# A change to a kernel

A Trainium2 kernel in Tile for eight cores. Each change is traced through the code before it is run; then its result is given, and at the end why.

## The inputs

From the reference program:

~~~python
D_MODEL = 1024
BATCH = 1
SEQ = 1024
DEPTH = 2
N_META = 16
BLK = 128
PAD_LEAD = BLK - N_META
D_MIX = 2 * D_MODEL
N_MIXERS = 4
D_GROUP = D_MIX // N_MIXERS
HEAD_DIM = 64
N_HG = D_GROUP // HEAD_DIM
FOX_HEADS = N_HG
MLA_HEADS = N_HG
MLA_NOPE = HEAD_DIM
MLA_ROPE = 32
MLA_V = HEAD_DIM
MLA_Q_RANK = D_MODEL // 4
MLA_KV_RANK = D_MODEL // 8
DSA_HEADS = N_HG
DSA_KV = 2
IDX_HEADS = 8
IDX_DIM = 64
TOPK_MAX = 256
SWA_HEADS = N_HG
SWA_KV = 2
WINDOW = 128
REL_BUCKETS = 32
REL_MAX_DIST = 128
ROPE_BASE = 10000.0
LN_EPS = 1e-5
RMS_EPS = 1e-6
NEG = -1e30
ALPHA = (2 * DEPTH) ** 0.25
BETA = (8 * DEPTH) ** -0.25
VALUE_COLS = ('a_v', 'c_v', 'd_v')
D_IN = sum(s for _, s in IN_COLS)
kernel_name = 'hymba_fox_mla_dsa_swa_deepnorm'
_drawn_inputs = setup_float32
def setup_float32(seed: int = 0) -> dict:
    key = jax.random.key(0)
    ks = jax.random.split(key, 16)
    f32 = jnp.float32
    col_scale = jnp.asarray(np.concatenate(
        [np.full((s,), BETA if name in VALUE_COLS else 1.0, dtype=np.float32) for name, s in IN_COLS]))
    ukv_scale = jnp.concatenate([jnp.ones((MLA_HEADS, MLA_NOPE), f32),
                                 jnp.full((MLA_HEADS, MLA_V), BETA, f32)], axis=-1).reshape(-1)
    return {
        'x': jax.random.normal(ks[0], (BATCH, SEQ, D_MODEL), f32),
        'meta_tokens': jax.random.normal(ks[1], (N_META, D_MODEL), f32),
        'ln0_g': 1.0 + 0.02 * jax.random.normal(ks[2], (D_MODEL,), f32),
        'ln0_b': 0.02 * jax.random.normal(ks[3], (D_MODEL,), f32),
        'rel_bias': 0.5 * jax.random.normal(ks[4], (REL_BUCKETS, DSA_HEADS + SWA_HEADS), f32),
        'w_in': jax.random.normal(ks[5], (DEPTH, D_MODEL, D_IN), f32) * D_MODEL ** -0.5 * col_scale,
        'b_f': 1.0 + 0.1 * jax.random.normal(ks[6], (DEPTH, FOX_HEADS), f32),
        'mla_gq': 1.0 + 0.02 * jax.random.normal(ks[7], (DEPTH, MLA_Q_RANK), f32),
        'mla_gkv': 1.0 + 0.02 * jax.random.normal(ks[8], (DEPTH, MLA_KV_RANK), f32),
        'w_uq': jax.random.normal(ks[9], (DEPTH, MLA_Q_RANK, MLA_HEADS * (MLA_NOPE + MLA_ROPE)), f32) * MLA_Q_RANK ** -0.5,
        'w_ukv': jax.random.normal(ks[10], (DEPTH, MLA_KV_RANK, MLA_HEADS * (MLA_NOPE + MLA_V)), f32) * MLA_KV_RANK ** -0.5 * ukv_scale,
        'sinks': 0.5 * jax.random.normal(ks[11], (DEPTH, SWA_HEADS), f32),
        'w_out': jax.random.normal(ks[12], (DEPTH, D_MIX, D_MODEL), f32) * D_MIX ** -0.5 * BETA,
        'ln_g': 1.0 + 0.02 * jax.random.normal(ks[13], (DEPTH, D_MODEL), f32),
        'ln_b': 0.02 * jax.random.normal(ks[14], (DEPTH, D_MODEL), f32),
    }
def setup_float32(seed=0):
    import zlib
    import numpy as np
    out = dict(_drawn_inputs(seed))
    spreads = {}
    factors = {'meta_tokens': 8.0,
     'ln0_g': 2.778,
     'ln0_b': 2.973,
     'rel_bias': 8.0,
     'b_f': 8.0,
     'mla_gq': 8.0,
     'mla_gkv': 8.0,
     'w_uq': 6.925,
     'w_ukv': 4.798,
     'sinks': 8.0}
    for name, (base, spread) in spreads.items():
        noise = np.random.default_rng([zlib.crc32(name.encode()), seed]).standard_normal(out[name].shape)
        drawn = base * np.exp(spread * noise) if base else spread * noise
        out[name] = __import__('jax').numpy.asarray(drawn.astype(out[name].dtype))
    for name, factor in factors.items():
        out[name] = (out[name] * factor).astype(out[name].dtype)
    return out
def setup_inputs():
    return {k: jnp.asarray(v).astype(jnp.bfloat16) for k, v in setup_float32(0).items()}
~~~

## The kernel

This version passes the check below. Parts that the changes do not touch are left out, as marked.

~~~python
import math
from contextlib import ExitStack, nullcontext
import numpy as np
import ml_dtypes
import concourse.bass as bass
import concourse.tile as tile
from concourse import mybir
from concourse.kernels.custom_comms.mesh import tile_mesh_allgather_device, tile_mesh_alltoall_device
F32 = mybir.dt.float32
F16 = mybir.dt.float16
BF = mybir.dt.bfloat16
ALU = mybir.AluOpType
ACT = mybir.ActivationFunctionType
AX = mybir.AxisListType.X
GROUPS = [list(range(8))]
NB = 8
TOKS = 130
BIG = 1.0e30
MS = 256.0
NB1 = 7
NB2 = 7
ZR = 1.125
TKR = 5
DLY = {"a": 2, "d": 4, "b": 3, "c": 4}
O_AQ, O_AK, O_AV, O_AF, O_AG = 0, 512, 1024, 1536, 1544
O_BCQ, O_BCKV, O_BKR, O_BG = 2056, 2312, 2440, 2472
O_CQ, O_CK, O_CV, O_CIQ, O_CIK, O_CIW, O_CG = 2984, 3496, 3624, 3752, 4264, 4328, 4336
O_DQ, O_DK, O_DV, O_DG = 4848, 5360, 5488, 5616
def input_shard_spec():
    s8 = ("core_a", "core_b", "hbm")
    return {
        "x": (None, s8, None),
        "meta_tokens": (s8, None),
        "w_uq": (None, None, s8),
        "w_ukv": (None, None, s8),
        "sinks": (None, s8),
        "b_f": (None, s8),
    }
def _bucket(d):
    n = np.maximum(d, 0)
    nf = np.maximum(n, 1).astype(np.float32)
    large = 16 + (np.log(nf / np.float32(16)) / np.float32(math.log(8.0)) * np.float32(16)).astype(np.int32)
    return np.where(n < 16, n, np.minimum(large, 31))
def _tables():
# ... lines 45 to 53 left out
    dist = x - 127
    oh = (_bucket(dist)[None, :] == np.arange(32)[:, None]).astype(np.float32)
    ohc = oh.copy()
    ohc[31, :] -= 1.0
    ohc[:, dist < 0] = 0.0
    ohd = oh.copy()
    ohd[:, (dist < 0) | (dist >= 128)] = 0.0
    t["ohcd"] = np.concatenate([ohc, ohd], axis=1).astype(ml_dtypes.bfloat16)
# ... lines 62 to 68 left out
    t["rope"] = np.concatenate([c, c, s, s], 0)
    y = np.arange(2048) - 1024
    t["idxm"] = np.where(y[None, :] > i[:, None], -BIG, -(y[None, :] + 1024.0) * 1e-30).astype(np.float32)
    t["idxmeta"] = np.broadcast_to((4000.0 - np.arange(16)) * 1e-30, (128, 16)).astype(np.float32).copy()
    t["iota8"] = np.broadcast_to(np.arange(8, dtype=np.float32), (128, 8)).copy()
    return t
def kernel(tc: tile.TileContext, ins: dict, outs: list) -> None:
    nc = tc.nc
    pid = nc.sync.partition_id()
    ctx = ExitStack()
    tabs = {k: nc.inline_tensor(v, name="tab_" + k) for k, v in _tables().items()}
    hank = nc.dram_tensor("hankel_rows", [2, 384], F16)
    with ctx:
        cp = ctx.enter_context(tc.tile_pool(name="const", bufs=1))
        wp = ctx.enter_context(tc.tile_pool(name="weights", bufs=1))
        ap_ = ctx.enter_context(tc.tile_pool(name="acts", bufs=1))
        kp = ctx.enter_context(tc.tile_pool(name="work", bufs=1))
        sp = ctx.enter_context(tc.tile_pool(name="small", bufs=2))
        ps = ctx.enter_context(tc.psum_pool(name="pss", bufs=1))
        _body(tc, nc, pid, ins, outs, tabs, hank, cp, wp, ap_, kp, sp, ps)
def weave(*gens):
    live = [[g, n] for g, n in gens]
    while live:
        for e in list(live):
            for _ in range(e[1]):
                try:
                    next(e[0])
                except StopIteration:
                    live.remove(e)
                    break
class PE:
    def __init__(self, eng):
        self.eng = eng
        self.last = None
    def __getattr__(self, k):
        return getattr(self.eng, k)
    def matmul(self, *a, **kw):
        r = self.eng.matmul(*a, **kw)
        self.last = r.ins
        return r
def wgen(*gens):
    live = [[g, n] for g, n in gens]
    while live:
        for e in list(live):
            for _ in range(e[1]):
                try:
                    next(e[0])
                except StopIteration:
                    live.remove(e)
                    break
                yield
def run(g):
    for _ in g:
        pass
def _body(tc, nc, pid, ins, outs, tabs, hank, cp, wp, apool, kp, sp, ps):
    V, S, G, T, Q = nc.vector, nc.scalar, nc.gpsimd, nc.tensor, nc.sync
    def bank(tag):
        return ps.tile([128, 512], F32, name=tag, tag=tag, bufs={"sm": 3, "p1": 2, "p2": 3}[tag])
    def sm():
        return bank("sm")
    def ctile(name, shape, dt):
        return cp.tile(shape, dt, name=name, tag=name)
    x_sb = kp.tile([128, 1024], BF, name="x_sb", tag="rl", bufs=2)
    xm_sb = kp.tile([2, 1024], BF, name="xm_sb", tag="rl", bufs=2)
    Q.dma_start(out=x_sb[:], in_=ins["x"][0, :, :])
    Q.dma_start(out=xm_sb[:], in_=ins["meta_tokens"][:, :])
    S.preload_act_table_set("natural_log_exp_and_others")
    def inv_sqrt(dst, src, t):
        S.activation(dst, src, ACT.Ln)
        S.activation(dst, dst, ACT.Exp, scale=-0.5)
        V.scalar_tensor_tensor(t, src, -0.5, dst, op0=ALU.mult, op1=ALU.mult)
        V.tensor_tensor(t, t, dst, op=ALU.mult)
        V.scalar_tensor_tensor(dst, t, 1.5, dst, op0=ALU.add, op1=ALU.mult)
    C = {}
    def load_const(k, dt):
        shp = list(tabs[k].shape)
        tag = {"ohcd": "of", "dmask": "rec"}.get(k)
        C[k] = kp.tile(shp, dt, name="c_" + k, tag=tag, bufs=2 if tag == "rec" else 1) if tag else ctile("c_" + k, shp, dt)
        Q.dma_start(out=C[k][:], in_=tabs[k][:, :])
    def wtile(name, shape, dt=BF):
        return wp.tile(shape, dt, name=name, tag=name)
    def load_early(l):
        w3 = ins["w_in"][l, :, :].rearrange("(k p) n -> p k n", p=128)
        W = {"w3": w3}
        W["WL"] = WL = kp.tile([128, 8, 416], BF, name="WL", tag="PT", bufs=2)
        W["WI"] = WI = kp.tile([128, 8, 584], BF, name="WI", tag="PT", bufs=2)
        Q.dma_start(out=WL[:], in_=w3[:, :, O_BCQ : O_BCQ + 416])
        Q.dma_start(out=WI[:], in_=w3[:, :, O_CIQ : O_CIQ + 584])
        return W
    load_const("eye32", F32)
    W = load_early(0)
    vraw = ctile("vraw", [54, 128], BF)
    rows = {}
    r0 = 0
    def vec_rows(key, src, n):
        nonlocal r0
        S.dma_start(out=vraw[r0 : r0 + n, :], in_=src)
        rows[key] = r0
        r0 += n
    vec_rows("ln0_g", ins["ln0_g"][:].rearrange("(c p) -> c p", p=128), 8)
    vec_rows("ln0_b", ins["ln0_b"][:].rearrange("(c p) -> c p", p=128), 8)
    for l in range(2):
        vec_rows(("ln_g", l), ins["ln_g"][l, :].rearrange("(c p) -> c p", p=128), 8)
        vec_rows(("ln_b", l), ins["ln_b"][l, :].rearrange("(c p) -> c p", p=128), 8)
        vec_rows(("gq", l), ins["mla_gq"][l, :].rearrange("(c p) -> c p", p=128), 2)
        vec_rows(("gkv", l), ins["mla_gkv"][l, :].rearrange("(c p) -> c p", p=128), 1)
    H = apool.tile([128, 8, TOKS], F32, name="H", tag="H")
    xh = apool.tile([128, 8, TOKS], F16, name="xh", tag="xh")
    xl = apool.tile([128, 8, TOKS], F16, name="xl", tag="xl")
    def split(hi, lo, src):
        S.copy(hi, src)
        V.tensor_tensor(lo, src, hi, op=ALU.subtract)
    rope_own = ctile("rope_own", [32, 2, TOKS], F32)
    for h in range(2):
        Q.dma_start(out=rope_own[:, h, 0:128], in_=tabs["rope"][32 * h : 32 * h + 32, bass.ds(pid * 128, 128)])
        Q.dma_start(out=rope_own[:, h, 128:130], in_=tabs["rope"][32 * h : 32 * h + 32, bass.ds(pid * 2 + 1024, 2)])
    for k, dt in [("eye16", F16), ("eyeb", BF), ("flip16", F16), ("causT", BF), ("utri", F32), ("iota8", F32)]:
        load_const(k, dt)
    ones32 = ctile("ones32", [128, 128], F32)
    G.memset(ones32[:], 1.0)
    vecs = ctile("vecs", [128, 54], F32)
    vraw32 = kp.tile([54, 128], F32, name="vraw32", tag="rec", bufs=2)
    def vcol(key, c=0):
        r = rows[key] + c
        return vecs[:, r : r + 1]
    xn = kp.tile([128, 1024], F32, name="xn", tag="sc")
    xnm = kp.tile([2, 1024], F32, name="xnm", tag="tmp")
    for src, dst, n in ((x_sb, xn, 128), (xm_sb, xnm, 2)):
        st = sp.tile([128, 2, 6], F32, name="st", tag="st")
        for h in range(2):
            V.bn_stats(st[0:n, h, :], src[0:n, 512 * h : 512 * h + 512])
        mv = sp.tile([128, 2], F32, name="mv", tag="mv")
        V.bn_aggr(mv[0:n, :], st[0:n, :, :])
        rs = sp.tile([128, 4], F32, name="rs", tag="rs")
        V.tensor_scalar(rs[0:n, 0:1], mv[0:n, 1:2], 1e-5, None, op0=ALU.add)
        inv_sqrt(rs[0:n, 1:2], rs[0:n, 0:1], rs[0:n, 2:3])
        if n == 128:
            V.tensor_scalar(dst[0:n, :], src[0:n, :], mv[0:n, 0:1], rs[0:n, 1:2], op0=ALU.subtract, op1=ALU.mult)
        else:
            V.scalar_tensor_tensor(rs[0:n, 3:4], mv[0:n, 0:1], -1.0, rs[0:n, 1:2], op0=ALU.mult, op1=ALU.mult)
            S.activation(dst[0:n, :], src[0:n, :], ACT.Identity, scale=rs[0:n, 1:2], bias=rs[0:n, 3:4])
    V.tensor_copy(vraw32[:], vraw[:])
    pt = sm()
    T.transpose(pt[:, 0:54], vraw32[:], C["eye32"][0:54, 0:54])
    V.tensor_copy(vecs[:], pt[:, 0:54])
    for c in range(8):
        p0 = bank("p2" if c % 2 else "sm")
        T.transpose(p0[:, 0:128], xn[:, 128 * c : 128 * c + 128], C["eye32"][:])
        T.transpose(p0[:, 128:130], xnm[:, 128 * c : 128 * c + 128], C["eye32"][0:2, 0:2])
        if c % 2:
            S.activation(H[:, c, :], p0[:, 0:TOKS], ACT.Identity, scale=vcol("ln0_g", c), bias=vcol("ln0_b", c))
        else:
            V.tensor_scalar(H[:, c, :], p0[:, 0:TOKS], vcol("ln0_g", c), vcol("ln0_b", c), op0=ALU.mult, op1=ALU.add)
    for h in range(2):
        split(xh[:, 4 * h : 4 * h + 4, :], xl[:, 4 * h : 4 * h + 4, :], H[:, 4 * h : 4 * h + 4, :])
    E = dict(locals())
    def setup2():
        idxm = ctile("idxm", [128, 1040], F32)
        Q.dma_start(out=idxm[:, 0:1024], in_=tabs["idxm"][:, bass.ds(1024 - pid * 128, 1024)])
        Q.dma_start(out=idxm[:, 1024:1040], in_=tabs["idxmeta"][:, :])
        for k, dt in [("rope", F32), ("ohcd", BF), ("dmask", F32)]:
            load_const(k, dt)
        relb = ctile("relb", [32, 2], BF)
        Q.dma_start(out=relb[:, 0:1], in_=ins["rel_bias"][:, bass.ds(pid, 1)])
        Q.dma_start(out=relb[:, 1:2], in_=ins["rel_bias"][:, bass.ds(pid + 8, 1)])
        sraw = ctile("sraw", [1, 4], BF)
        Q.dma_start(out=sraw[:, 0:2], in_=ins["sinks"][:, :].rearrange("l o -> o l"))
        Q.dma_start(out=sraw[:, 2:4], in_=ins["b_f"][:, :].rearrange("l o -> o l"))
        QK = {}
        for nm in ("Qa", "Ka", "Qc", "Kc", "Qd", "Kd", "QB1", "QB2", "KB1", "KB2", "QB31", "KB31", "KBP1"):
            QK[nm] = apool.tile([128, 1040], F16, name=nm, tag=nm)
            r = 96 if nm[1] == "B" and nm != "QB31" and nm != "KB31" else 64
            if nm not in ("QB1", "KB1"):
                G.memset(QK[nm][r:128, :], 0.0)
            if nm == "Qa":
                G.memset(QK["Qa"][64:66, :], 1.0)
            r = {"Ka": 96, "Kc": 64, "Kd": 64, "KB2": 96}.get(nm)
            if r is not None:
                G.memset(QK[nm][r : r + 2, :], MS)
        QK["VX"] = apool.tile([128, 9, 3, 128], F16, name="VX", tag="VX")
        G.memset(QK["VX"][:, :, :, 64:128], 1.0)
        for nm in ("VB", "VBl"):
            QK[nm] = apool.tile([128, 9, 128], F16, name=nm, tag=nm)
# ... lines 252 to 262 left out
        hrow = kp.tile([1, 2, 384], F16, name="hrow", tag="rec", bufs=2)
# ... lines 264 to 267 left out
        T.matmul(p0[0:1, 0:384], lhsT=relb[:, 1:2], rhs=C["ohcd"][:, 384:768], start=True, stop=True)
        V.tensor_tensor(hrow[:, 1, :], p0[0:1, 0:384], C["dmask"][:], op=ALU.add)
        Q.dma_start(out=hank[:, :].rearrange("(o a) b -> o a b", o=1), in_=hrow[:])
        HK, HM, HMM = [], [], []
# ... lines 272 to 284 left out
        p0 = sm()
        T.matmul(p0[:, 0:4], lhsT=ones32[0:1, :], rhs=sraw32[:], start=True, stop=True)
        V.tensor_copy(sbc[:], p0[:, 0:4])
        E.update(HK=HK, HM=HM, HMM=HMM, sbc=sbc)
        yield
    E["setup2"] = setup2()
    for l in range(2):
        _layer(tc, nc, pid, ins, outs, l, E, W)
        if l == 0:
            W = E["W_next"]
def _layer(tc, nc, pid, ins, outs, l, E, W):
    V, S, G, T, Q = nc.vector, nc.scalar, nc.gpsimd, PE(nc.tensor), nc.sync
    cp, wp, apool, kp, sp, ps = (E[k] for k in ("cp", "wp", "apool", "kp", "sp", "ps"))
    bank, sm, split, vcol, C, wtile = (E[k] for k in ("bank", "sm", "split", "vcol", "C", "wtile"))
    eye16, eyeb, flip, causT = (C[k] for k in ("eye16", "eyeb", "flip16", "causT"))
    flipm = flip[0:16, 112:128]
    H, xh, xl, ones32, inv_sqrt, rope_own = (E[k] for k in ("H", "xh", "xl", "ones32", "inv_sqrt", "rope_own"))
    first = l == 0
    w3, WL, WI = W["w3"], W["WL"], W["WI"]
    def gather(dst, src, stream):
        tile_mesh_allgather_device(tc, dst, src, "R p f -> S p R f", replica_groups=GROUPS, stream=stream)
    XA = apool.tile([128, 8, 8, TOKS], F16, name="XA", tag="XA")
    gather(XA[:].rearrange("p r c t -> p r (c t)"), xh[:].rearrange("p c t -> p (c t)"), "x")
    WX = wtile("WX", [128, 8, 128])
    with nullcontext() if first else tc.issue_after(E["wx_after"]):
        V.tensor_copy(WX[:, :, 0:64], WI[:, :, 512:576])
        V.tensor_copy(WX[:, :, 64:96], WL[:, :, 384:416])
        V.tensor_scalar(WX[:, :, 96:112], WL[:, :, 400:416], -1.0, None, op0=ALU.mult)
        V.tensor_copy(WX[:, :, 112:128], WL[:, :, 384:400])
    def load_mid(l_):
        w = ins["w_in"][l_, :, :].rearrange("(k p) n -> p k n", p=128)
        WH = wtile("WH", [128, 8, 6 * 64])
        WV = wtile("WV", [128, 8, 193])
        grp = (pid // 4) * 64
        Q.dma_start(out=WH[:, :, 0:64], in_=w[:, :, bass.ds(pid * 64 + O_AQ, 64)])
        Q.dma_start(out=WH[:, :, 64:128], in_=w[:, :, bass.ds(pid * 64 + O_AK, 64)])
        Q.dma_start(out=WV[:, :, 0:64], in_=w[:, :, bass.ds(pid * 64 + O_AV, 64)])
        Q.dma_start(out=WV[:, :, 64:128], in_=w[:, :, bass.ds(grp + O_CV, 64)])
        Q.dma_start(out=WV[:, :, 128:192], in_=w[:, :, bass.ds(grp + O_DV, 64)])
        Q.dma_start(out=WV[:, :, 192:193], in_=w[:, :, bass.ds(pid + O_AF, 1)])
        Q.dma_start(out=WH[:, :, 256:320], in_=w[:, :, bass.ds(pid * 64 + O_DQ, 64)])
        Q.dma_start(out=WH[:, :, 320:384], in_=w[:, :, bass.ds(grp + O_DK, 64)])
        Q.dma_start(out=WH[:, :, 128:192], in_=w[:, :, bass.ds(pid * 64 + O_CQ, 64)])
        Q.dma_start(out=WH[:, :, 192:256], in_=w[:, :, bass.ds(grp + O_CK, 64)])
        UQ = wtile("UQ", [128, 2, 128])
        Q.dma_start(out=UQ[:, :, 0:96], in_=ins["w_uq"][l_, :, :].rearrange("(k p) n -> p k n", p=128))
        UKV = wtile("UKV", [128, 192])
        Q.dma_start(out=UKV[:, 64:192], in_=ins["w_ukv"][l_, :, :])
        return {"WH": WH, "WV": WV, "UQ": UQ, "UKV": UKV}
    def load_wg(l_):
        w = ins["w_in"][l_, :, :].rearrange("(k p) n -> p k n", p=128)
        WG = []
        for i, (o1, o2) in enumerate(((O_AG, O_BG), (O_CG, O_DG))):
            t = wp.tile([128, 8, 8, 2, 64], BF, name="WG", tag="wbig", bufs=2)
            G.tensor_copy(t[:, :, 0, :, 0:1], PLB[:, 5, 0:16].rearrange("p (a b c) -> p a b c", b=2, c=1))
            for k in range(8):
                for u, o in ((0, o1), (1, o2)):
                    Q.dma_start(out=t[:, k, :, u, :], in_=w[:, k, o : o + 512].rearrange("p (r d) -> p r d", d=64))
            WG.append(t)
        return WG
    if first:
        next(E["setup2"])
        W.update(load_mid(0))
    WH, WV, UQ, UKV = (W[k] for k in ("WH", "WV", "UQ", "UKV"))
    QK = E["QK"]
    idxm, c256, sinkv = E["idxm"], E["c256"], E["sinkv"]
    def own(lhs, M, lo=True, tag="sm"):
        p = bank(tag)
        n = 16 if lo else 8
        for i in range(n):
            T.matmul(p[0:M, 0:TOKS], lhsT=lhs(i % 8), rhs=(xh if i < 8 else xl)[:, i % 8, :], start=(i == 0), stop=(i == n - 1))
        return p
    PLI = kp.tile([128, 2, TOKS], F16, name="PLI", tag="PLI")
    p = own(lambda k: WX[:, k, :], 128)
    S.copy(PLI[0:64, 0, :], p[0:64, 0:TOKS])
    S.copy(PLI[64:128, 0, :], p[0:64, 0:TOKS])
    V.tensor_tensor(PLI[0:64, 1, :], p[0:64, 0:TOKS], PLI[0:64, 0, :], op=ALU.subtract)
    t1 = kp.tile([128, TOKS], F32, name="kr1", tag="nr", bufs=2)
    t2 = kp.tile([128, TOKS], F32, name="kr2", tag="nr", bufs=2)
    V.tensor_tensor(t1[0:32, :], p[64:96, 0:TOKS], rope_own[:, 0, :], op=ALU.mult)
    V.tensor_tensor(t2[0:32, :], p[96:128, 0:TOKS], rope_own[:, 1, :], op=ALU.mult)
    V.tensor_tensor(t1[0:32, :], t1[0:32, :], t2[0:32, :], op=ALU.add)
    V.tensor_copy(PLI[64:96, 1, :], t1[0:32, :])
    V.tensor_tensor(PLI[96:128, 1, :], t1[0:32, :], PLI[64:96, 1, :], op=ALU.subtract)
    PAI = apool.tile([128, 8, 2, TOKS], F16, name="PAI", tag="PAI")
    gather(PAI[:].rearrange("p r c t -> p r (c t)"), PLI[:].rearrange("p c t -> p (c t)"), "i")
    IQ = kp.tile([128, 8, 128], F16, name="IQ", tag="IQ")
    for g in range(4):
        p = own(lambda k: WI[:, k, 128 * g : 128 + 128 * g], 128, first, "p2")
        for hh in range(2):
            h = 2 * g + hh
            src = p[64 * hh : 64 * hh + 64, 0:128]
            S.copy(IQ[0:64, h, :], src)
            V.tensor_tensor(IQ[64:128, h, :], src, IQ[0:64, h, :], op=ALU.subtract)
# ... lines 379 to 381 left out
    iw = sp.tile([128, 8], F32, name="iw", tag="iw")
    V.tensor_copy(iw[:], p[:, 0:8])
    PLB = kp.tile([128, 6, TOKS], F16, name="PLB", tag="PL")
    PAB = apool.tile([128, 8, 6, TOKS], F16, name="PAB", tag="PA")
    def latents():
        raws = []
        for c in range(3):
            p = own(lambda k: WL[:, k, 128 * c : 128 * c + 128], 128)
            raw = kp.tile([128, TOKS], F32, name="raw", tag="raw", bufs=3)
# ... lines 391 to 393 left out
        for chunks, dim, scl, gk, base in (((0, 1), 256.0, 96.0, "gq", 0), ((2,), 128.0, 1.0, "gkv", 4)):
            pss = bank("p1")
            for c in chunks:
                sq = kp.tile([128, TOKS], F32, name="sq", tag="sq", bufs=2)
# ... lines 398 to 400 left out
            ms = kp.tile([128, TOKS], F32, name="ms", tag="ms", bufs=2)
            V.tensor_scalar(ms[:], pss[:, 0:TOKS], scl / dim, scl * 1e-6, op0=ALU.mult, op1=ALU.add)
            rstd = kp.tile([128, TOKS], F32, name="rstd", tag="rstd", bufs=2)
            nt = kp.tile([128, TOKS], F32, name="nt", tag="sq", bufs=2)
            inv_sqrt(rstd[:], ms[:], nt[:])
            for c in chunks:
                nr = kp.tile([128, TOKS], F32, name="nr", tag="nr", bufs=2)
# ... lines 408 to 419 left out
    WG = []
    def setup():
        if first:
            next(E["setup2"])
            yield
    def fullcols(A, c, j):
        if j < 2:
            return A[:, 4 * j : 4 * j + 4, c, 0:128]
        return A[:, :, c, 128:130]
    def dcols(j):
        return slice(512 * j, 512 * j + 512) if j < 2 else slice(1024, 1040)
    sc = kp.tile([128, 1040], F32, name="sc", tag="sc")
    def scoring():
        for h in range(8):
            rl = kp.tile([128, 1040], F32, name="rl", tag="rl", bufs=2)
            for j in range(3):
                n = 512 if j < 2 else 16
                o = bank("p2")
                T.matmul(o[:, 0:n], lhsT=IQ[:, h, :], rhs=fullcols(PAI, 0, j), start=True, stop=not first)
                if first:
                    T.matmul(o[:, 0:n], lhsT=IQ[0:64, h, :], rhs=fullcols(PAI[0:64], 1, j), start=False, stop=True)
                S.activation(rl[:, dcols(j)], o[:, 0:n], ACT.Relu)
            V.scalar_tensor_tensor(sc[:], rl[:], iw[:, h : h + 1], (idxm if h == 0 else sc)[:], op0=ALU.mult, op1=ALU.add)
            yield
# ... lines 444 to 446 left out
    VX = QK["VX"]
    Vt = {"a": VX[:, :, 0, :], "c": VX[:, :, 1, :], "d": VX[:, :, 2, :]}
    def proj(nm):
        i = "acd".index(nm)
        for j in range(3):
            p = bank("sm")
            n = 512 if j < 2 else 16
            for k in range(8):
                T.matmul(p[:, 0:n], lhsT=WH[:, k, 128 * i : 128 * i + 128], rhs=fullcols(XA, k, j), start=(k == 0), stop=(k == 7))
            S.mul(Qt[nm][0:64, dcols(j)], p[0:64, 0:n], 0.125)
            S.copy(Kt[nm][0:64, dcols(j)], p[64:128, 0:n])
            yield
    fl = sp.tile([128, 9], F32, name="fl", tag="fl")
    XM = kp.tile([128, 8, 16], F16, name="XM", tag="XM")
    PM2 = kp.tile([128, 2, 16], F16, name="PM2", tag="PM2")
    def tokblk(A, c, b):
        if b < 8:
            return A[:, b, c, 0:128]
        return XM[:, c, :] if A is XA else PM2[:, c - 4, :]
    def projv():
        V.memset(fl[:], 0.0)
        V.tensor_copy(XM[:].rearrange("p c (r t) -> p r c t", t=2), XA[:, :, :, 128:130])
        for b0 in range(0, 9, 2):
            p = bank("sm")
            nb = min(2, 9 - b0)
            M = 128 if b0 < 8 else 16
# ... lines 473 to 481 left out
    def rows_from_cols(cols, dst, row, meta, delay):
        pair = sp.tile([128, 9, 2], F16, name="pair", tag="pair")
# ... lines 484 to 487 left out
        after = T.last
# ... lines 489 to 500 left out
    def fox():
        V.tensor_scalar(fl[:], fl[:], E["sbc"][:, 2 + l : 3 + l], None, op0=ALU.add)
        ab = sp.tile([128, 9], F32, name="ab", tag="ab")
# ... lines 504 to 506 left out
        lf = sp.tile([128, 9], F32, name="lf", tag="lf")
# ... lines 508 to 515 left out
        tot = sp.tile([128, 9], F32, name="tot", tag="tot")
        V.tensor_copy(tot[:], pcs[:, 16:25])
        inc = sp.tile([128, 9], F32, name="inc", tag="inc")
        V.tensor_tensor_scan(inc[:], ones32[:, 0:9], tot[:], 0.0, op0=ALU.mult, op1=ALU.add)
        ncs = sp.tile([128, 9], F32, name="ncs", tag="ncs")
        V.tensor_tensor(ncs[:], tot[:], inc[:], op=ALU.subtract)
        V.tensor_tensor(ncs[:], ncs[:], pcs[:, 0:9], op=ALU.subtract)
        ncs2 = sp.tile([128, 9], F32, name="ncs2", tag="ncs2")
# ... lines 524 to 527 left out
    def projb():
        for j in range(3):
# ... lines 530 to 537 left out
            r1 = kp.tile([64, 512], F32, name="r1", tag="rec", bufs=2)
            r2 = kp.tile([64, 512], F32, name="r2", tag="of")
# ... lines 540 to 553 left out
            def pcols(r0):
                if j < 2:
                    return PAI[r0 : r0 + 32, 4 * j : 4 * j + 4, 1, 0:128]
                return PAI[r0 : r0 + 32, :, 1, 128:130]
            def ocols(t, r0):
                return t[r0 : r0 + 32, d].rearrange("p (r t) -> p r t", r=4 if j < 2 else 8)
# ... lines 560 to 566 left out
        for b0, nb in ((0, 4), (4, 4), (8, 1)):
            p = sm()
            M = 128 if b0 < 8 else 16
# ... lines 570 to 577 left out
    MA = []
    def topk():
        bs = sp.tile([128, 16], F32, name="bs", tag="bs")
        mx8 = sp.tile([128, 8], F32, name="mx8", tag="mx8")
        V.max(mx8[:], sc[:])
        tmp = kp.tile([128, 1040], F32, name="tmp", tag="tmp")
# ... lines 584 to 591 left out
        y = kp.tile([128, 1040], F16, name="y", tag="IQ")
        ge = kp.tile([128, 1040], F16, name="ge", tag="ge")
        V.tensor_scalar(tmp[:], sc[:], bs[:, 3:4], bs[:, 3:4], op0=ALU.max, op1=ALU.subtract)
        V.tensor_scalar(y[:], tmp[:], bs[:, 6:7], None, op0=ALU.mult)
        def count(mid, step):
            cnt = sp.tile([128, 2], F32, name="cnt", tag="cnt")
            S.activation(ge[:], y[:], ACT.Sign, bias=mid[:], accum_out=cnt[:, 0:1])
            S.activation(cnt[:, 1:2], cnt[:, 0:1], ACT.Sign, bias=E["c529"][:])
            nm_ = sp.tile([128, 1], F32, name="mid", tag="mid")
            S.activation(nm_[:], cnt[:, 1:2], ACT.Identity, scale=-0.5 * step, bias=mid[:])
            return nm_
        mid = sp.tile([128, 1], F32, name="mid", tag="mid")
# ... lines 604 to 610 left out
        mid = sp.tile([128, 1], F32, name="mid", tag="mid")
# ... lines 612 to 616 left out
        lo_ = sp.tile([128, 1], F32, name="lo_", tag="lo_")
        hi_ = sp.tile([128, 1], F32, name="hi_", tag="hi_")
# ... lines 619 to 621 left out
        cnt = sp.tile([128, 2], F32, name="cnt", tag="cnt")
        gb = kp.tile([128, 1040], BF, name="gb", tag="IQ")
# ... lines 624 to 627 left out
        oh = sp.tile([128, 8], F32, name="oh", tag="oh")
# ... lines 629 to 636 left out
        msk = kp.tile([128, 1040], BF, name="msk", tag="PL")
        V.tensor_scalar(msk[:], sc[:], lo_[:], -BIG, op0=ALU.is_lt, op1=ALU.mult)
        MA.append(apool.tile([128, 8, 1040], BF, name="MA", tag="XA"))
        gather(MA[0][:], msk[:], "m")
        yield
    SG = [kp.tile([128, 8, TOKS], F32, name="SG0", tag="SG0"), kp.tile([128, 8, TOKS], F16, name="SG1", tag="SG1")]
    RG = ((0, 3), (3, 6), (6, 8))
    def gates():
        for hf in range(2):
            n = 16 if hf == 0 and first else 8
            for r0, r1 in RG:
# ... lines 648 to 657 left out
                th = kp.tile([128, 3 * TOKS], F32, name="th", tag="th")
# ... lines 659 to 665 left out
    OTX = []
    def alloc_ot():
        t = apool.tile([128, 6, 8, TOKS], F16, name="OTX", tag="PA")
        OTX.append(t)
        o1 = t[:, 0:ns].rearrange("p s r t -> p (s r t)").rearrange("p (r s t) -> p r s t", r=8, s=ns)
        m1 = t[:, 2 : 2 + ns].rearrange("p s r t -> p (s r t)").rearrange("p (r s t) -> p r s t", r=8, s=ns)
        o2, m2 = t[:, 4:5].rearrange("p s r t -> p r s t"), t[:, 5:6].rearrange("p s r t -> p r s t")
        if first:
            G.memset(o1[0:64, :, 1, :], 0.0)
        else:
            G.memset(o1[:, :, :, 128:130], 0.0)
            G.memset(o2[:, :, :, 128:130], 0.0)
        return o1, m1, o2, m2
    P3 = [(KB3, QB3)] if first else []
    AT = {
# ... lines 681 to 686 left out
    def emit(p, base, ops):
        for n, (c0, c1, lt, rt) in enumerate(ops):
            T.matmul(p[:, c0 - base : c1 - base], lhsT=lt, rhs=rt, start=(n == 0), stop=(n == len(ops) - 1))
    def p1(nm):
        A = AT[nm]
        hb = hbs.get(nm)
        mt2 = sp.tile([128, 3, 9], F32, name="mt2", tag="mt2")
# ... lines 694 to 697 left out
        for i in range(nmeta):
# ... lines 699 to 703 left out
            for n, (lt, rt) in enumerate(ops):
                T.matmul(pm[:, 16 * i : 16 * i + 16], lhsT=lt, rhs=rt, start=(n == 0), stop=(n == len(ops) - 1))
        if first:
            ops = [(qt[:, 1024:1040], kt[:, 1024:1040]) for (kt, qt) in A["p1"]]
            if nm != "d":
                ops.append((causT[0:16, 0:16], eyeb[0:16, 0:16]))
            if hb is not None:
                ops.append((E["HMM"][hb][:], flipm))
            for n, (lt, rt) in enumerate(ops):
                T.matmul(pm[0:16, 128:144], lhsT=lt, rhs=rt, start=(n == 0), stop=(n == len(ops) - 1))
        V.reduce_max(mt2[:, 2, 0:nmeta], pm[:, 0 : 16 * nmeta].rearrange("p (a b) -> p a b", b=16), AX)
        if first:
            V.reduce_max(mt2[0:16, 0, 8:9], pm[0:16, 128:144], AX)
        yield
        if nm == "d":
            kt, qt = A["p1"][0]
            for g in range(4):
                pr = bank("p1")
                for u in range(2):
                    i = 2 * g + u
# ... lines 724 to 737 left out
        else:
            for i in range(8):
                for bk in range(2):
                    a, b = 512 * bk, min(128 * (i + 1), 512 * bk + 512)
                    if a >= b:
                        continue
                    pr = bank("p1")
                    ops = [(a, b, qt[:, 128 * i : 128 * i + 128], kt[:, a:b]) for (kt, qt) in A["p1"]]
                    if nm == "c":
                        ops.append((a, b, eyeb[:], MA[0][:, i, a:b]))
                        for j in (i - 1, i):
                            if j >= 0 and a <= 128 * j < b:
                                ops.append((128 * j, 128 * j + 128, E["HK"][0][:, 128 * (i - j) : 128 * (i - j) + 128], flip[:]))
                    elif a <= 128 * i < b:
# ... lines 752 to 755 left out
        mt = sp.tile([128, 9], F32, name="mt", tag="mt")
# ... lines 757 to 759 left out
        else:
            V.tensor_scalar(mt[:], mt[:], -1.0 / MS, None, op0=ALU.mult)
        yield from rows_from_cols(mt[:], A["m"], A["row"], first, DLY[nm])
    PTs = {}
    def p2(nm):
        A = AT[nm]
        hb = hbs.get(nm)
        PT = kp.tile([128, 4608], F16, name="PT", tag="PT", bufs=2)
        PM = kp.tile([16, 1040], F16, name="PM", tag="PM", bufs=2)
# ... lines 769 to 771 left out
        if nm == "d":
            kt, qt = A["p2"][0]
            for g in range(4):
                pr = bank("p2")
                w = 0
                for u in range(2):
# ... lines 778 to 785 left out
                    w += q1 - q0
                S.activation(PT[:, o : o + w], pr[:, 0:w], ACT.Exp)
                o += w
                yield
        else:
            for j in range(8):
                q0 = 128 * j
                offs[j] = (o, q0, 1024)
                for bk in range(2):
                    a, b = max(q0, 512 * bk), 512 * bk + 512
                    if a >= b:
                        continue
                    pr = bank("p2")
                    ops = [(a, b, kt[:, q0 : q0 + 128], qt[:, a:b]) for (kt, qt) in A["p2"]]
                    if nm == "c":
# ... lines 801 to 807 left out
                    emit(pr, a, ops)
                    S.activation(PT[:, o : o + b - a], pr[:, 0 : b - a], ACT.Exp)
                    o += b - a
                    yield
        mq1 = 128 if nm == "d" else 1024
        for bk in range(2):
            a, b = 512 * bk, min(512 * bk + 512, mq1)
            if a >= b:
                continue
            pr = bank("p2")
            ops = [(a, b, kt[:, 1024:1040], qt[:, a:b]) for (kt, qt) in A["p2"]]
            if nm == "c":
                for i in range(a // 128, b // 128):
                    ops.append((128 * i, 128 * i + 128, MA[0][:, i, 1024:1040], eyeb[:]))
            if hb is not None and bk == 0:
                ops.append((0, 128, flipm, E["HM"][hb][:]))
            emit(pr[0:16], a, ops)
            S.activation(PM[0:16, a:b], pr[0:16, 0 : b - a], ACT.Exp)
            yield
        if first:
            pr = bank("p2")
            ops = [(0, 16, kt[:, 1024:1040], qt[:, 1024:1040]) for (kt, qt) in A["p2"]]
            if nm != "d":
                ops.append((0, 16, eyeb[0:16, 0:16], causT[0:16, 0:16]))
            if hb is not None:
                ops.append((0, 16, flipm, E["HMM"][hb][:]))
            emit(pr[0:16], 0, ops)
            S.activation(PM[0:16, 1024:1040], pr[0:16, 0:16], ACT.Exp)
        yield
    def av(nm):
        A = AT[nm]
        PT, PM, offs = PTs[nm]
        mq1 = 128 if nm == "d" else 1024
        if nm == "d":
            es = kp.tile([1, 1040], F16, name="es", tag="MHa")
            for j in range(3 if first else 2):
                d = dcols(j)
                n = d.stop - d.start
                pe = sm()
                T.matmul(pe[0:1, 0:n], lhsT=c256[A["row"] : A["row"] + 2, :], rhs=A["m"][A["row"] : A["row"] + 2, d], start=True, stop=True)
                S.activation(es[:, d], pe[0:1, 0:n], ACT.Exp, bias=E["sbc"][0:1, l : l + 1])
        for ch in range(3 if first else 2):
            d = dcols(ch)
# ... lines 851 to 871 left out
            rec = kp.tile([64, 512], F32, name="rec", tag="rec", bufs=2)
            S.activation(rec[:, 0:n], pv[64:128, 0:n], ACT.Ln)
            S.activation(rec[:, 0:n], rec[:, 0:n], ACT.Exp, scale=-1.0)
            def dest(sl, pr0):
                OT = OTS[-1][0] if nm in "ab" else OTS[-1][2]
                if ch < 2:
                    return OT[pr0 : pr0 + 64, 4 * ch : 4 * ch + 4, sl, 0:128]
                return OT[pr0 : pr0 + 64, :, sl, 128:130]
# ... lines 880 to 883 left out
            else:
                of = kp.tile([64, 512], F32, name="of", tag="of")
                V.tensor_tensor(of[:, 0:n], pv[0:64, 0:n], rec[:, 0:n], op=ALU.mult)
                S.copy(dest(0, A["prow"]), vw(of[:, 0:n]))
                V.tensor_tensor(dest(A["lo"], A["prow"]), vw(of[:, 0:n]), dest(0, A["prow"]), op=ALU.subtract)
            yield
    def chain(*gs):
        for g in gs:
            yield from g
    OTS = []
    WO = []
    def mid_loads():
        if not first:
            gB = kp.tile([128, 1024], BF, name="gB", tag="rl", bufs=2)
            bB = kp.tile([128, 1024], BF, name="bB", tag="rl", bufs=2)
            Q.dma_start(out=gB[:], in_=ins["ln_g"][1, :].unsqueeze(0).broadcast_to([128, 1024]))
            Q.dma_start(out=bB[:], in_=ins["ln_b"][1, :].unsqueeze(0).broadcast_to([128, 1024]))
            OTS.extend((gB, bB))
        return
        yield
    def late_loads():
        for hf in range(2):
            t = wp.tile([128, 2, 8, 512], BF, name="WO", tag="wbig", bufs=2)
# ... lines 907 to 911 left out
            WO.append(t)
        if first:
            E["W_next"] = load_mid(1)
        OTS.append(alloc_ot())
        return
        yield
    def send1():
        OT1, MX1, _, _ = OTS[-1]
        tile_mesh_alltoall_device(
            tc, MX1.rearrange("p r s t -> p r (s t)"), OT1.rearrange("p r s t -> p r (s t)"), replica_groups=GROUPS, stream="o1"
        )
        yield
    def foxproj():
        fx, pd, pc = fox(), proj("d"), proj("c")
        for g in (fx, pd, pd, pd, fx, pc, pc, fx, pc):
            next(g)
            yield
# ... lines 929 to 931 left out
    main = chain(
        bg,
        mid_loads(),
        wgen((p1("a"), 2), (projb(), 1), (gates(), 2)),
        late_loads(),
        wgen((p1("d"), 1), (p2("a"), 2)),
        wgen((p1("b"), 2), (p2("d"), 1), (av("a"), 1)),
        wgen((p2("b"), 2), (av("d"), 1)),
    )
# ... lines 941 to 944 left out
    run(tk)
    weave((p1("c"), 2), (chain(av("b"), send1()), 1))
    if not first:
        gB, bB = OTS[0:2]
    OT1, MX1, OT2, MX2 = OTS[-1]
    MHa = kp.tile([128, 8, TOKS], F16, name="MHa", tag="MHa")
    MLa = kp.tile([128, 8, TOKS], F16, name="MLa", tag="MLa")
    if not first:
        xsl = kp.tile([128, 8, TOKS], F16, name="xsl", tag="ge")
        S.mul(MLa[:], H[:], math.sqrt(2.0))
        V.scalar_tensor_tensor(xsl[:], H[:], math.sqrt(2.0), MLa[:], op0=ALU.mult, op1=ALU.subtract)
    mixed = []
    def mix1():
        if first:
            mf = kp.tile([128, 8, TOKS], F32, name="mf", tag="tmp")
            V.tensor_tensor(mf[:], MX1[:, :, 0, :], MX1[:, :, 1, :], op=ALU.add)
            V.tensor_tensor(mf[:], mf[:], SG[0][:], op=ALU.mult)
            mixed.append(S.copy(MHa[:], mf[:]).ins)
            mixed.append(V.tensor_tensor(MLa[:], mf[:], MHa[:], op=ALU.subtract).ins)
        else:
            mixed.append(V.tensor_tensor(MHa[:], MX1[:, :, 0, :], SG[0][:], op=ALU.mult).ins)
        yield
    g = p2("c")
    for _ in range(7):
        next(g)
    weave((g, 1), (mix1(), 1))
    with ExitStack() as es_:
        for i_ in mixed:
            es_.enter_context(tc.issue_after(i_))
        run(av("c"))
    tile_mesh_alltoall_device(
        tc, MX2.rearrange("p r s t -> p r (s t)"), OT2.rearrange("p r s t -> p r (s t)"), replica_groups=GROUPS, stream="o2"
    )
    MHc = kp.tile([128, 8, TOKS], F16, name="MHc", tag="IQ")
    if not first:
        P = [bank("p1"), bank("p1")]
        for oh in range(2):
            for i in range(8):
                T.matmul(P[oh][:], lhsT=MHa[:, i, 0:128], rhs=WO[oh][:, 0, i, :], start=(i == 0), stop=False)
            for c in range(4):
                for xs in (MLa, xsl):
                    T.matmul(P[oh][:, 128 * c : 128 * c + 128], lhsT=xs[:, 4 * oh + c, 0:128], rhs=eye16[:], start=False, stop=False)
        V.tensor_tensor(MHc[:], MX2[:, :, 0, :], SG[1][:], op=ALU.mult)
        st = sp.tile([128, 2, 6], F32, name="st", tag="st")
        for oh in range(2):
            for i in range(8):
                T.matmul(P[oh][:], lhsT=MHc[:, i, 0:128], rhs=WO[oh][:, 1, i, :], start=False, stop=(i == 7))
            V.bn_stats(st[:, oh, :], P[oh][:])
        mv = sp.tile([128, 2], F32, name="mv", tag="mv")
        V.bn_aggr(mv[:], st[:])
        rs = sp.tile([128, 4], F32, name="rs", tag="rs")
        V.tensor_scalar(rs[:, 0:1], mv[:, 1:2], 1e-5, None, op0=ALU.add)
        inv_sqrt(rs[:, 1:2], rs[:, 0:1], rs[:, 2:3])
        V.scalar_tensor_tensor(rs[:, 3:4], mv[:, 0:1], -1.0, rs[:, 1:2], op0=ALU.mult, op1=ALU.mult)
        xo = kp.tile([128, 2, 512], F32, name="xo", tag="tmp")
        OB = kp.tile([128, 1024], BF, name="OB", tag="PL")
        OA = apool.tile([128, 2, 8, 512], BF, name="OA", tag="XA")
        V.tensor_scalar(xo[:, 0, :], P[0][:], mv[:, 0:1], rs[:, 1:2], op0=ALU.subtract, op1=ALU.mult)
        S.activation(xo[:, 1, :], P[1][:], ACT.Identity, scale=rs[:, 1:2], bias=rs[:, 3:4])
        for oh in range(2):
            cs = slice(512 * oh, 512 * oh + 512)
            V.tensor_tensor(xo[:, oh, :], xo[:, oh, :], gB[:, cs], op=ALU.mult)
            V.tensor_tensor(OB[:, cs], xo[:, oh, :], bB[:, cs], op=ALU.add)
            gather(OA[:, oh], OB[:, cs], "x" if oh else "m")
            (S if oh else Q).dma_start(out=outs[0][0, :, cs].rearrange("(r p) n -> p r n", p=128), in_=OA[:, oh])
        return
    E["W_next"].update(E["load_early"](1))
    Z = kp.tile([128, 8, TOKS], F32, name="Z", tag="sc")
    z2 = kp.tile([128, 8, TOKS], F32, name="z2", tag="tmp")
    sums = []
    def wout(srcs, hf, base, scale, stats):
        for o0, o1 in RG:
            w = (o1 - o0) * TOKS
            p = sm()
            for o in range(o0, o1):
                n = 8 * len(srcs)
                for i in range(n):
                    T.matmul(
                        p[:, TOKS * (o - o0) : TOKS * (o - o0 + 1)], lhsT=WO[o // 4][:, hf, i % 8, 128 * (o % 4) : 128 * (o % 4) + 128],
                        rhs=srcs[i // 8][:, i % 8, :], start=(i == 0), stop=(i == n - 1),
                    )
            V.scalar_tensor_tensor(Z[:, o0:o1, :], base[:, o0:o1, :], scale, p[:, 0:w].rearrange("p (r t) -> p r t", t=TOKS), op0=ALU.mult, op1=ALU.add)
            if stats:
                S.activation(z2[:, o0:o1, :], Z[:, o0:o1, :], ACT.Square)
    wout([MHa, MLa], 0, H, math.sqrt(2.0), False)
    E["wx_after"] = V.tensor_tensor(MHc[:], MX2[:, :, 0, :], SG[1][:], op=ALU.mult).ins
    wout([MHc], 1, Z, 1.0, True)
    for src in (Z, z2):
        p = bank("p1")
        for o in range(8):
            T.matmul(p[:, 0:TOKS], lhsT=ones32[:], rhs=src[:, o, :], start=(o == 0), stop=(o == 7))
        sums.append(p)
    mu = kp.tile([128, TOKS], F32, name="mu", tag="ms", bufs=2)
    S.mul(mu[:], sums[0][:, 0:TOKS], 1.0 / 1024)
    va = kp.tile([128, TOKS], F32, name="va", tag="ms", bufs=2)
    nt = kp.tile([128, TOKS], F32, name="nt", tag="sq", bufs=2)
    V.tensor_tensor(nt[:], mu[:], mu[:], op=ALU.mult)
    V.scalar_tensor_tensor(va[:], sums[1][:, 0:TOKS], 1.0 / 1024, nt[:], op0=ALU.mult, op1=ALU.subtract)
    V.tensor_scalar(va[:], va[:], 0.0, 1e-5, op0=ALU.max, op1=ALU.add)
    rs_ = kp.tile([128, TOKS], F32, name="rs_", tag="rstd", bufs=2)
    nt = kp.tile([128, TOKS], F32, name="nt", tag="sq", bufs=2)
    inv_sqrt(rs_[:], va[:], nt[:])
    for h in range(2):
        hs = slice(4 * h, 4 * h + 4)
        V.tensor_tensor(Z[:, hs, :], Z[:, hs, :], mu[:].unsqueeze(1).broadcast_to([128, 4, TOKS]), op=ALU.subtract)
        V.tensor_tensor(Z[:, hs, :], Z[:, hs, :], rs_[:].unsqueeze(1).broadcast_to([128, 4, TOKS]), op=ALU.mult)
        for o in range(4 * h, 4 * h + 4):
            if o % 4:
                S.activation(H[:, o, :], Z[:, o, :], ACT.Identity, scale=vcol(("ln_g", l), o), bias=vcol(("ln_b", l), o))
            else:
                V.tensor_scalar(H[:, o, :], Z[:, o, :], vcol(("ln_g", l), o), vcol(("ln_b", l), o), op0=ALU.mult, op1=ALU.add)
        split(xh[:, hs, :], xl[:, hs, :], H[:, hs, :])
~~~

## The check

Each version is built for the chip and then run in the instruction-level simulator with its race detector on. The run must end, and the outputs must be finite and agree with the reference within bounds. A version can fail by a data race, a semaphore race, a deadlock, NaN or inf, wrong values, a read of memory that it has not written, or a refusal by the build. The simulator fills memory that was never written with NaN and refuses most reads of bytes that still belong to an earlier tile. Tile gives a tile its slot at its first write; tiles of one tag take their slots in the order in which the code first writes them, while other ready work may be reordered; a deadlock over slots is found when the kernel is built.

## Change 1, to the kernel above

~~~diff
--- before.py
+++ after.py
@@ -5,6 +5,7 @@
 import concourse.bass as bass
 import concourse.tile as tile
 from concourse import mybir
+from concourse.libnrt import PhysicalAddress, get_dma_mask_from_physical, logical_to_physical_core_id
 from concourse.kernels.custom_comms.mesh import tile_mesh_allgather_device, tile_mesh_alltoall_device
 F32 = mybir.dt.float32
 F16 = mybir.dt.float16
@@ -96,6 +97,19 @@
                 except StopIteration:
                     live.remove(e)
                     break
+def collect(tc, nc, dst, src):
+    with tc.collective(replica_groups=GROUPS, shared_outs=[dst[:]], sems=1, stream="fin") as cc:
+        for arm in tc.SwitchCoreId([mybir.EngineType.Pool], n=256):
+            first = arm.logical - arm.logical % 8
+            phys = [logical_to_physical_core_id(first + r, arm.node_id_4, trn_type="TRN2") for r in range(8)]
+            masks = [get_dma_mask_from_physical(p, phys[0]) for p in phys]
+            me = arm.logical % 8
+            to = PhysicalAddress.from_phys(phys[0], node_id=arm.node_id_4)
+            cc.remote_dma(
+                dst[:, me, :], src[:], remote_sem=cc.sems[0], pid=to.pnc, routing_id=to.rid, dma_engine_mask=masks[me]
+            )
+            if me == 0:
+                cc.wait_inc(cc.sems[0], sum(m.bit_count() for m in masks), acquire=[dst[:]])
 class PE:
     def __init__(self, eng):
         self.eng = eng
@@ -998,15 +1012,18 @@
         V.scalar_tensor_tensor(rs[:, 3:4], mv[:, 0:1], -1.0, rs[:, 1:2], op0=ALU.mult, op1=ALU.mult)
         xo = kp.tile([128, 2, 512], F32, name="xo", tag="tmp")
         OB = kp.tile([128, 1024], BF, name="OB", tag="PL")
-        OA = apool.tile([128, 2, 8, 512], BF, name="OA", tag="XA")
+        OA = apool.tile([128, 8, 1024], BF, name="OA", tag="XA")
         V.tensor_scalar(xo[:, 0, :], P[0][:], mv[:, 0:1], rs[:, 1:2], op0=ALU.subtract, op1=ALU.mult)
         S.activation(xo[:, 1, :], P[1][:], ACT.Identity, scale=rs[:, 1:2], bias=rs[:, 3:4])
         for oh in range(2):
             cs = slice(512 * oh, 512 * oh + 512)
             V.tensor_tensor(xo[:, oh, :], xo[:, oh, :], gB[:, cs], op=ALU.mult)
             V.tensor_tensor(OB[:, cs], xo[:, oh, :], bB[:, cs], op=ALU.add)
-            gather(OA[:, oh], OB[:, cs], "x" if oh else "m")
-            (S if oh else Q).dma_start(out=outs[0][0, :, cs].rearrange("(r p) n -> p r n", p=128), in_=OA[:, oh])
+        collect(tc, nc, OA, OB)
+        for oh in range(2):
+            (S if oh else Q).dma_start(
+                out=outs[0][0, 512 * oh : 512 * oh + 512, :].rearrange("(r p) n -> p r n", p=128), in_=OA[:, 4 * oh : 4 * oh + 4]
+            )
         return
     E["W_next"].update(E["load_early"](1))
     Z = kp.tile([128, 8, TOKS], F32, name="Z", tag="sc")
@@ -1023,17 +1040,24 @@
                         p[:, TOKS * (o - o0) : TOKS * (o - o0 + 1)], lhsT=WO[o // 4][:, hf, i % 8, 128 * (o % 4) : 128 * (o % 4) + 128],
                         rhs=srcs[i // 8][:, i % 8, :], start=(i == 0), stop=(i == n - 1),
                     )
+            if stats and o0:
+                col_sums()
             V.scalar_tensor_tensor(Z[:, o0:o1, :], base[:, o0:o1, :], scale, p[:, 0:w].rearrange("p (r t) -> p r t", t=TOKS), op0=ALU.mult, op1=ALU.add)
             if stats:
                 S.activation(z2[:, o0:o1, :], Z[:, o0:o1, :], ACT.Square)
+                todo.append((o0, o1))
+        if stats:
+            col_sums()
+    todo = []
+    def col_sums():
+        o0, o1 = todo.pop()
+        for src, p in zip((Z, z2), sums):
+            for o in range(o0, o1):
+                T.matmul(p[:, 0:TOKS], lhsT=ones32[:], rhs=src[:, o, :], start=(o == 0), stop=(o == 7))
     wout([MHa, MLa], 0, H, math.sqrt(2.0), False)
     E["wx_after"] = V.tensor_tensor(MHc[:], MX2[:, :, 0, :], SG[1][:], op=ALU.mult).ins
+    sums.extend((bank("p1"), bank("p1")))
     wout([MHc], 1, Z, 1.0, True)
-    for src in (Z, z2):
-        p = bank("p1")
-        for o in range(8):
-            T.matmul(p[:, 0:TOKS], lhsT=ones32[:], rhs=src[:, o, :], start=(o == 0), stop=(o == 7))
-        sums.append(p)
     mu = kp.tile([128, TOKS], F32, name="mu", tag="ms", bufs=2)
     S.mul(mu[:], sums[0][:, 0:TOKS], 1.0 / 1024)
     va = kp.tile([128, TOKS], F32, name="va", tag="ms", bufs=2)
@@ -1043,14 +1067,19 @@
     V.tensor_scalar(va[:], va[:], 0.0, 1e-5, op0=ALU.max, op1=ALU.add)
     rs_ = kp.tile([128, TOKS], F32, name="rs_", tag="rstd", bufs=2)
     nt = kp.tile([128, TOKS], F32, name="nt", tag="sq", bufs=2)
-    inv_sqrt(rs_[:], va[:], nt[:])
+    S.activation(rs_[:], va[:], ACT.Ln)
+    S.activation(rs_[:], rs_[:], ACT.Exp, scale=-0.5)
     for h in range(2):
         hs = slice(4 * h, 4 * h + 4)
         V.tensor_tensor(Z[:, hs, :], Z[:, hs, :], mu[:].unsqueeze(1).broadcast_to([128, 4, TOKS]), op=ALU.subtract)
-        V.tensor_tensor(Z[:, hs, :], Z[:, hs, :], rs_[:].unsqueeze(1).broadcast_to([128, 4, TOKS]), op=ALU.mult)
+    V.scalar_tensor_tensor(nt[:], va[:], -0.5, rs_[:], op0=ALU.mult, op1=ALU.mult)
+    V.tensor_tensor(nt[:], nt[:], rs_[:], op=ALU.mult)
+    V.scalar_tensor_tensor(rs_[:], nt[:], 1.5, rs_[:], op0=ALU.add, op1=ALU.mult)
+    for o in range(8):
+        V.scalar_tensor_tensor(Z[:, o, :], Z[:, o, :], vcol(("ln_g", l), o), rs_[:], op0=ALU.mult, op1=ALU.mult)
+        S.activation(xh[:, o, :], Z[:, o, :], ACT.Identity, bias=vcol(("ln_b", l), o))
+    for h in range(2):
+        hs = slice(4 * h, 4 * h + 4)
         for o in range(4 * h, 4 * h + 4):
-            if o % 4:
-                S.activation(H[:, o, :], Z[:, o, :], ACT.Identity, scale=vcol(("ln_g", l), o), bias=vcol(("ln_b", l), o))
-            else:
-                V.tensor_scalar(H[:, o, :], Z[:, o, :], vcol(("ln_g", l), o), vcol(("ln_b", l), o), op0=ALU.mult, op1=ALU.add)
-        split(xh[:, hs, :], xl[:, hs, :], H[:, hs, :])
+            V.tensor_scalar(H[:, o, :], Z[:, o, :], vcol(("ln_b", l), o), None, op0=ALU.add)
+        V.tensor_tensor(xl[:, hs, :], H[:, hs, :], xh[:, hs, :], op=ALU.subtract)
~~~

### Trace

1. The diff, hunk by hunk.
   - Import: `PhysicalAddress`, `get_dma_mask_from_physical` and `logical_to_physical_core_id`.
   - New `collect`: one collective on stream "fin" with one semaphore, remote DMAs from `src` into `dst[:, me, :]`, and a wait in one arm.
   - Layer 1 tail: `OA` becomes [128, 8, 1024] BF under tag "XA". Two gathers become one `collect`, and the two output DMAs are cut by rows instead of columns.
   - `wout`: the column sums over `Z` and `z2` move inside it through `todo` and `col_sums`, using two "p1" banks taken earlier.
   - Layer 0 norm: `inv_sqrt` is unrolled around the mean subtraction. Gain and rstd are fused, `xh` comes from `Z` plus bias, and `H` and `xl` follow.

2. `wout` by hand. `RG` is (0,3), (3,6), (6,8). The first call has `stats` False, so `col_sums` and `todo` are untouched.
   - Second call, block 0: `o0` is 0, so no sums run. `Z[:,0:3]` and `z2[:,0:3]` are written and (0,3) is pushed.
   - Block 3: after that block's matmuls, `col_sums` pops (0,3) and sums o = 0..2 with `start` at o = 0. Then (3,6) is pushed.
   - Block 6: (3,6) is popped, and (6,8) is pushed. The closing call pops (6,8), with `stop` at o = 7.
   - Each bank gets eight matmuls, and `todo` never holds two entries. Both closures are assigned before the call that needs them.

3. Do two open accumulation groups clear each other? `sums.extend((bank("p1"), bank("p1")))` takes two tiles, and "p1" has `bufs` 2, so they are two banks. The Trainium skill's PSUM page says a starting matmul clears written bits over its own 2 KiB bank only. The groups for Z and z2 are therefore independent. The block results sit in "sm" banks, which are different tiles again, so those starts do not reach the sums.

4. Can the early "p1" tiles deadlock? Their first writes are sums[0] then sums[1] in the first `col_sums`. Earlier "p1" tiles belong to `p1`, whose readers come earlier in the code. No other "p1" tile is taken before `mu` and `va` read the sums. Within `wout`, a sums matmul needs Z of an earlier block only, and that Z write needs only matmuls already issued. No cycle forms.

5. The layer 0 norm. `mu`, `va` and `nt` are produced as before. `rs_` gets exp(-0.5 ln va). The two half-loop subtractions give Z - mu. Then `nt` = -0.5·va·rs, `nt` = nt·rs, and rs = (nt + 1.5)·rs, which is the body of `inv_sqrt` in the same order. `nt` is filled by mu² first, but the name is rebound to a second "sq" tile before the Newton step writes it. The `va` operation that reads the old one is already issued, and there are two slots.

6. Next, Z[:, o] = (Z·g)·rs, with shapes [128,130], a [128,1] scalar and [128,130]. `xh` = Z + b on ScalarE, rounded to F16. `H` = Z + b on VectorE in F32, and `xl` = H - xh. `H` is (z - mu)·rs·g + b, the old value in another order. `xh` may differ from rounded `H` by an ulp at most, and `xl` takes that difference up. All operands are SBUF starting at partition 0, so the quadrant rule for two SBUF inputs does not arise. Readers of the old `xh` and `H` precede these writes in code, and Tile orders the write after the read. Values close.

7. `collect`, the sends. Every arm computes `phys` for the eight cores of its group, and `to` is built from `phys[0]`. There is no loop over destinations: the one `cc.remote_dma` sends OB (2048 bytes per partition) to slot `me` of `dst` on core 0.
   - me = 0: slot 0 of core 0's OA.
   - me = 3: slot 3 of core 0's OA.
   - me = 7: slot 7 of core 0's OA.
   Core 0's OA is filled completely, 8 × 1024. On cores 1 to 7 nothing is written by any arm.

8. The semaphore count. Sender r uses `masks[r]`, and core 0 waits for the sum of the bit counts of all eight masks. If each engine of a mask increments once, the sum equals the arrivals, in line with the DMA page's account that each participating engine posts its own increment. Within `collect` the semaphore is used by these sends and this wait only. An intermediate count cannot satisfy the wait. Core 0's side closes on these lines.

9. Can a sender overwrite core 0's `MA`, which held slot "XA"? `shared_outs=[dst[:]]` declares the destination to the collective. How readiness is signalled inside it is not printed, so no fault can be claimed there. The size is 16384 bytes per partition, the same as the old 2 × 8 × 512 × 2, within MA's 8 × 1040 × 2 = 16640.

10. The output reads. After `collect` the code runs, with no condition on the core, `in_=OA[:, 4 * oh : 4 * oh + 4]` into `outs[0][0, 512 * oh : ...]`. The row index (r p) matches the token split, and on core 0 both halves are right: oh = 0 takes ranks 0..3 and rows 0..511, oh = 1 the rest. Who writes these bytes on core 1? The removed block's `gather(OA[:, oh], OB[:, cs], ...)` filled all eight ranks on every core, and its completion went with it. The new block's only arriving data, and its only `wait_inc`, are under `me == 0` or addressed to `phys[0]`.

11. Is there another writer of `OA` on core 1? Its only mentions are the tile call, `collect` and the two output DMAs. Even core 1's own slot 1 is not copied locally, because its OB goes to core 0. So core 1 reads 16384 bytes per partition that were last written as `MA` mask data and never as `OA`. The declaration in `shared_outs` may give the tile its slot, but it moves no bytes. The same holds on cores 2 to 7 on every schedule.

12. Weighing. The arithmetic and the PSUM regrouping hold, and core 0's output is complete. On seven cores the output DMAs read a tile no instruction filled, in a slot that held `MA`. That is certain on every schedule and would be met at the read, before any comparison of values. The doubt is whether those cores' reads are tracked or only core 0's result counts. The forecast is a refused read of stale or unwritten bytes.

Verdict before the run: it reads memory that it has not written, or goes out of bounds (chance of passing: 36 in 100).

### Result

The version read memory that it had not written, or went out of bounds.

~~~text
concourse.bass_interp.WorkerFailure: Worker process crashed during simulation: 2 (exit code 1), 3 (exit code 1), 4 (exit code 1), 5 (exit code 1), 6 (exit code 1), 7 (exit code 1), 8 (exit code 1)
Worker 2 raised RuntimeError: Attempt to read data for sbuf tensor OA_4306 (id: 374) accessed memory that's potentially conflicting with
- MA_3665 (line 653, id: 341)
(The other workers' errors are in this exception's `raised`, and on stderr.)
~~~

## Trying a fix

Steps 10 and 11 found this. Worker 2, like workers 3 to 8, reads OA_4306 (id 374) where the slot still holds MA_3665 (id 341). A repair must fill OA on every core that reads it; addressing all eight cores also keeps every core's output.

~~~diff
--- before.py
+++ after.py
@@ -103,12 +103,13 @@
             first = arm.logical - arm.logical % 8
             phys = [logical_to_physical_core_id(first + r, arm.node_id_4, trn_type="TRN2") for r in range(8)]
-            masks = [get_dma_mask_from_physical(p, phys[0]) for p in phys]
             me = arm.logical % 8
-            to = PhysicalAddress.from_phys(phys[0], node_id=arm.node_id_4)
-            cc.remote_dma(
-                dst[:, me, :], src[:], remote_sem=cc.sems[0], pid=to.pnc, routing_id=to.rid, dma_engine_mask=masks[me]
-            )
-            if me == 0:
-                cc.wait_inc(cc.sems[0], sum(m.bit_count() for m in masks), acquire=[dst[:]])
+            masks = [get_dma_mask_from_physical(p, phys[me]) for p in phys]
+            for d in range(8):
+                to = PhysicalAddress.from_phys(phys[d], node_id=arm.node_id_4)
+                cc.remote_dma(
+                    dst[:, me, :], src[:], remote_sem=cc.sems[0], pid=to.pnc, routing_id=to.rid,
+                    dma_engine_mask=get_dma_mask_from_physical(phys[me], phys[d])
+                )
+            cc.wait_inc(cc.sems[0], sum(m.bit_count() for m in masks), acquire=[dst[:]])
 class PE:
     def __init__(self, eng):
~~~

Each sender fills its own slot on all eight cores, so every OA receives 8 × 1024 elements, and each core's announced count is the sum over the masks its eight senders use. The output DMAs then wait for that count. The risks are the collective's handling of eight sends from one core, the larger set of arms, and a hidden fault in the norm. They weigh less than the certain cure of the read. Chance of passing: 72 in 100.

The patched version passed the check.

The patched version passed, but was not run on a chip. The run confirms a complete fill with agreeing counts, not what the check compares on each core. The patch cures the fault and gives up the single destination: 64 sends instead of 8. Two wordings are off. "like workers 3 to 8": only worker 2's error is printed. "the larger set of arms": `n=256` is unchanged; each arm holds eight sends.

## Why change 1 failed

The rule is the check's: most reads of bytes that still belong to an earlier tile are refused, and this one was. It applies on each core separately, so a complete `OA` on the first core does nothing for the others. Before the change, the two `gather` calls filled `OA` on all cores ahead of the output DMAs. In `collect` every core's one send goes to `phys[0]`, so on the other seven cores nothing writes `OA`, while both output DMAs still read it there.

That the `wait_inc` stands under `me == 0` is not the fault. It only declares a count. A read after the arms join waits for the largest count that any arm announced, and the join pads the other arms up to it. Padding brings no data.

On a chip the failing version would store leftover mask bytes from those seven cores; the read itself harms nothing, and the first core's rows are unaffected. Not run.

The trace in hindsight. The forecast was right, and steps 10 and 11 decided it. The sizes hold: 8 × 1024 × 2 = 16384 and 8 × 1040 × 2 = 16640 bytes.

Two steps are false in a detail. Step 1 speaks of a wait in one arm, but every arm whose `arm.logical` is a multiple of eight announces it; each core still runs one arm only. Step 4 gives all earlier "p1" tiles to `p1`, but `latents` takes them too, with `pss = bank("p1")`, and so does `fox`, with `pcs`. Its conclusion stands, since `ms` reads `pss` right there, and `tot` and `ncs` read `pcs` within `fox`. Step 8 rested on an assumption that each engine of a mask increments once; the patched version announces its counts by the same sum on every core and passed, which agrees with it. Step 9 left the readiness signal open, and no run isolates it. Step 12's doubt, whether such reads are tracked on the other cores, is settled by worker 2's message; workers 3 to 8 crashed as well, but their errors are not printed. Whether the check compares the values on those cores stays open.

To carry over. When an all-gather is replaced by a send to one core, check on each other core who writes the destination tile before every read that is not conditioned on the core.
